# A change to a kernel

A Trainium2 kernel in Tile. Each change is traced through the code before it is run; then its result is given, and at the end why.

## The inputs

From the reference program:

~~~python
D_MODEL = 1024
BATCH = 1
SEQ = 256
DEPTH = 1
D_MIX = D_MODEL
HEAD_DIM = 64
RET_WIDTH = D_MIX // 2
SB_WIDTH = D_MIX - RET_WIDTH
N_RET_HEADS = RET_WIDTH // HEAD_DIM
N_SB_HEADS = SB_WIDTH // HEAD_DIM
RET_CHUNK = 128
SB_BLOCK = 128
ROPE_BASE = 10000.0
IN_COLS = 4 * RET_WIDTH + 3 * SB_WIDTH
N_KEYS = 128
N_EXPERTS = N_KEYS * N_KEYS
PEER_HEADS = 8
PEER_TOPK = 16
PEER_QDIM = 256
PEER_HALF = PEER_QDIM // 2
PEER_BLOCK = 128
EPS = 1e-6
N_ATTN_HEADS = 8
N_KV_GROUPS = 2
HEADS_PER_GROUP = N_ATTN_HEADS // N_KV_GROUPS
ATTN_WIDTH = N_ATTN_HEADS * HEAD_DIM
CONV_WIDTH = D_MODEL - ATTN_WIDTH
KV_WIDTH = N_KV_GROUPS * HEAD_DIM
N_BRANCH = 3
CMP_BLOCK = 32
CMP_STRIDE = 16
CMP_HIDDEN = 4 * HEAD_DIM
SEL_BLOCK = 64
SEL_TOPK = 16
WINDOW = 512
Q_BLOCK = 128
CONV_K = 3
D_FF = 4 * D_MODEL
IN_WIDTH = ATTN_WIDTH + 6 * KV_WIDTH + N_BRANCH * N_ATTN_HEADS + 3 * CONV_WIDTH
NEG = -1e30
FORCE_BONUS = 1e4
_drawn_inputs = setup_inputs
def setup_inputs(seed=0):
    out = dict(first_inputs(seed))
    for name, value in second_inputs(seed + 1).items():
        if name != "x":
            out[name + "_2"] = value
    return out
def setup_inputs(seed=0):
    import zlib
    import numpy as np
    out = dict(_drawn_inputs(seed))
    spreads = {}
    factors = {'g_mix_norm_2': 3.368,
     'g_q_2': 8.0,
     'g_k_2': 8.0,
     'b_cmp1_2': 8.0,
     'b_cmp2_2': 38.911,
     'g_out_2': 4.856,
     'g_ffn_norm_2': 4.425}
    for name, (base, spread) in spreads.items():
        noise = np.random.default_rng([zlib.crc32(name.encode()), seed]).standard_normal(out[name].shape)
        drawn = base * np.exp(spread * noise) if base else spread * noise
        out[name] = __import__('jax').numpy.asarray(drawn.astype(out[name].dtype))
    for name, factor in factors.items():
        out[name] = (out[name] * factor).astype(out[name].dtype)
    return out
~~~

## The kernel

This version passes the check below. Parts that the changes do not touch are left out, as marked.

~~~python
from contextlib import ExitStack
import numpy as np
import concourse.bass as bass
import concourse.tile as tile
from concourse import mybir
F32 = mybir.dt.float32
F32R = mybir.dt.float32r
BF16 = mybir.dt.bfloat16
I32 = mybir.dt.int32
U16 = mybir.dt.uint16
AF = mybir.ActivationFunctionType
OP = mybir.AluOpType
AX = mybir.AxisListType
PSUM = bass.MemoryType.PSUM
P = 128
T = 256
D = 1024
KT = 8
# ... lines 19 to 33 left out
def interleave(*streams):
    gens = [[e[0], e[1], e[2] if len(e) > 2 else 0.0] for e in streams]
    while gens:
        gens.sort(key=lambda e: e[2])
        e = gens[0]
        try:
            e[2] += (next(e[0]) or 1.0) / e[1]
        except StopIteration:
            gens.remove(e)
class Core:
# ... lines 44 to 50 left out
    def pool(self, name, bufs=1, space=None, stack=None):
        kw = {"reuse_waits": "tile"} if space is None else {"space": space, "reuse_waits": "tile"}
        return (stack or self.ctx).enter_context(self.tc.tile_pool(name=name, bufs=bufs, **kw))
    def unit(self, ap, n=1024):
        nc = self.nc
        st = self.wst.tile([P, 1024], F32, tag="wst", name="wst")
        nc.sync.dma_start(st[:, :n], ap)
        hi = self.whi.tile([P, 1024], F32R, tag="whi", name="whi")
        self.last_hi = nc.scalar.activation(hi[:, :n], st[:, :n], AF.Copy)
        lo = self.wlo.tile([P, 1024], F32R, tag="wlo", name="wlo")
        nc.vector.tensor_tensor(lo[:, :n], st[:, :n], hi[:, :n], OP.subtract)
        return hi, lo
    def raw_unit(self, ap, n=1024):
        st = self.wst.tile([P, 1024], F32, tag="wst", name="wst")
        self.nc.sync.dma_start(st[:, :n], ap)
        return st
    def mm3(self, ps, w, x, order=range(KT)):
        self.mm3s([(ps, w)], x, order)
    def mm3s(self, items, x, order=range(KT), shared=False):
# ... lines 70 to 72 left out
        for n, k in enumerate(order):
            s = slice(k * P, (k + 1) * P)
            for e, (ps, (wh, wl)) in enumerate(items):
                first = n == 0 and not (shared and e)
# ... lines 77 to 79 left out
    def feed(self, k, gain, ms, sq, acc=None):
# ... lines 81 to 94 left out
    def after(self, later, earlier):
        self.tc.add_manual_dep(later.ins, earlier.ins.name,
                               mybir.DependencyInfo(mybir.DependencyClass.NoSync, mybir.DependencyReason.DATA), reason="table set")
# ... lines 98 to 115 left out
        r, t = tiles or [pool.tile([P, n], F32, tag=tag + x, name=tag + x) for x in "rt"]
# ... lines 117 to 122 left out
    def colsum(self, ps, sq, ntiles, w=None):
# ... lines 124 to 136 left out
    def setup(self):
# ... lines 138 to 145 left out
        self.hh = act.tile([P, KT, T], F32R, name="hh")
        self.hl = act.tile([P, KT, T], F32R, name="hl")
# ... lines 148 to 150 left out
        self.ident, self.blk, self.iota = (self.cst[:, n * P:(n + 1) * P] for n in range(3))
# ... lines 152 to 157 left out
    def load_x(self):
        src = self.a["xT"].rearrange("p (k t) -> p k t", k=KT)
# ... lines 160 to 164 left out
    def block1(self):
        nc, a = self.nc, self.a
        with ExitStack() as st:
# ... lines 168 to 177 left out
            NS = 32
# ... lines 179 to 181 left out
            def ada(n, npe):
                src = a["ada"][n].rearrange("p (k c) -> p k c", k=KT)
                ws = []
                for k in (0, 4):
                    ws.append(p1.tile([P, 4, 512], F32, tag="ada", name="ada", bufs=4))
                    nc.sync.dma_start(ws[-1], src[:, k:k + 4, :])
                w = [ws[k // 4][:, k % 4, :] for k in range(KT)]
                acc = tm.tile([P, 512], F32, tag="adacc", name="adacc")
# ... lines 190 to 202 left out
            def ada1(k, w, NPE):
                acc = tm.tile([P, 256], F32, tag="adacc", name="adac1")
# ... lines 205 to 217 left out
            hh, hl = self.hh, self.hl
# ... lines 219 to 223 left out
            for nm, quarter in (("sin", 0.0), ("cos", 0.25)):
# ... lines 225 to 229 left out
                rest = 2 * np.pi
                src = ang
                for bits in (6, 14, 22):
# ... lines 233 to 235 left out
                    src = r
# ... lines 237 to 255 left out
            def fetch(k):
                w = p1.tile([P, KT, 256], F32, tag="ada", name="ada1", bufs=4)
                nc.sync.dma_start(w, a["ada1"][k].rearrange("p (k c) -> p k c", k=KT))
                ada1(k, w, NP[k])
                wqk[k] = self.unit(a["wqk"][k])
            fetch(0)
            for k in range(KT):
                if k + 1 < KT:
                    fetch(k + 1)
                wh, wl = wqk[k]
# ... lines 266 to 305 left out
            def proj_v(base, dst):
                for half in range(2):
                    pss = [pj.tile([P, T], F32, tag="pj", name="pv") for _ in range(2)]
                    for part in range(2):
                        wh, wl = self.unit(a["win"][base + 2 * half + part])
                        for tt in range(2):
                            for k in range(4):
                                kk = 4 * part + k
                                xs = slice(tt * P, (tt + 1) * P)
                                ws = slice(k * 256, (k + 1) * 256)
# ... lines 316 to 335 left out
            def proj_g():
                for b in range(2):
                    for ps in pair_unit(8 + 2 * b):
                        if ps is not None:
                            nc.scalar.activation(rg[:, 2 * b:2 * b + 2, :], ps, AF.Copy)
# ... lines 341 to 345 left out
            def scores(z, k, q, m, e):
                s = slice(64 * e, 64 * e + 64)
                nc.tensor.matmul(z[:, 0:256], k[s, m, 0:P], q[s, m, :], start=True, stop=False, skip_group_check=True)
                nc.tensor.matmul(z[:, 256:384], k[s, m, P:T], q[s, m, P:T], start=False, stop=False, skip_group_check=True)
            def pv(y, v, w, m):
                for e in range(2):
                    hs = slice((2 * m + e) * 64, (2 * m + e) * 64 + 64)
                    o = y[64 * e:64 * e + 64, :]
                    nc.tensor.matmul(o, v[:, 0, hs], w[:, e, 0:256], start=True, stop=False, skip_group_check=True)
                    nc.tensor.matmul(o[:, P:T], v[:, 1, hs], w[:, e, 256:384], start=False, stop=True, skip_group_check=True)
            def stick():
                for m in range(4):
                    z = scp.tile([P, 2, 512], F32, tag="sc", name="z")
                    for e in range(2):
                        scores(z[:, e, :], sk, sqn, m, e)
                        nc.tensor.matmul(z[:, e, 0:P], identb, mskb, start=False, stop=False, skip_group_check=True)
                        nc.tensor.matmul(z[:, e, 256:384], identb, mskb, start=False, stop=True, skip_group_check=True)
                    yield
                    zz = z[:, :, 0:384]
                    ab = tm.tile([P, 2, 384], F32, tag="skab", name="skab")
                    nc.scalar.activation(ab, zz, AF.Abs)
                    self.act_le(ab, ab, AF.Exp, scale=-1.0)
                    self.act_le(ab, ab, AF.Ln, bias=1.0)
                    nls = ab
                    nc.vector.scalar_tensor_tensor(nls, zz, 0.0, ab, OP.max, OP.add)
                    yield
                    for e in range(2):
                        nc.tensor.matmul(z[:, e, 0:256], ntri, nls[:, e, 0:256], start=False, stop=False, skip_group_check=True)
                        nc.tensor.matmul(z[:, e, P:T], self.nones, nls[:, e, 256:384], start=False, stop=False, skip_group_check=True)
                        nc.tensor.matmul(z[:, e, 256:384], ntri, nls[:, e, 256:384], start=False, stop=True, skip_group_check=True)
# ... lines 376 to 380 left out
                    nc.scalar.activation(ysb[:, m, :], y[:, :T], AF.Copy)
                    yield
            def reten():
                for m in range(4):
# ... lines 385 to 392 left out
                    nc.scalar.activation(yrt[:, m, :], y[:, :T], AF.Copy)
# ... lines 394 to 396 left out
            def chain(*gs):
                for g in gs:
                    yield from g
# ... lines 400 to 407 left out
            def stick_norm():
                mixed[1] = [p1.tile([P, 4, T], F32R, tag=t, name="mixs" + t) for t in ("sk", "sqn")]
                mh, ml = mixed[1]
                for b in range(2):
# ... lines 412 to 420 left out
                    nc.scalar.activation(mh[:, sl, :], yn, AF.Copy)
                    nc.vector.tensor_tensor(ml[:, sl, :], yn, mh[:, sl, :], OP.subtract)
                    yield
            def ret_norm():
# ... lines 425 to 427 left out
                for b in range(2):
# ... lines 429 to 440 left out
                    ycs.append(yc)
                    yield
                self.lnexp(self.act_other(rg, rg, AF.Silu))
                for b in range(2):
                    sl = slice(2 * b, 2 * b + 2)
                    nc.vector.tensor_tensor(ycs[b], ycs[b], rg[:, sl, :], OP.mult)
                    nc.scalar.activation(mh[:, sl, :], ycs[b], AF.Copy)
                    nc.vector.tensor_tensor(ml[:, sl, :], ycs[b], mh[:, sl, :], OP.subtract)
# ... lines 449 to 452 left out
            def wout(half):
                last = half == 0
                if last:
                    ms2.append(psm.tile([P, 512], F32, tag="ms", name="ms2"))
                for pr in range(4):
                    ws = self.unit(a["wout"][4 * half + pr])
                    pss = pj.tile([P, 2, T], F32, tag="pj", name="po")
                    for e in range(2):
                        w = [x.rearrange("p (k c) -> p k c", k=4)[:, :, e * P:(e + 1) * P] for x in ws]
# ... lines 462 to 471 left out
                    yield
            SH = (0.9,1.4,0.235)
            S2 = (1.21,3.0,0.495)
            X = (2,6,12)
            interleave((chain(proj_v(16, sv), proj_r(False), proj_r(True), proj_v(12, rv)), SH[0]),
                       (chain(proj_s(False, pqk[1]), proj_s(True, pqk[0]), stick(), stick_norm()), SH[1]), (rest_ada(0, X[0]), SH[2], X[1]), (load_dec(), 1.0, X[2]))
            interleave((chain(proj_g(), wout(1)), S2[0]), (chain(reten(), ret_norm()), S2[1]), (rest_ada(X[0], 6), S2[2]))
            nc.vector.scalar_tensor_tensor(sc2, self.mod[:, 32:40], 1.0, self.cols("n2"), OP.add, OP.mult)
            for _ in wout(0):
                pass
            self.dump("ysb", ysb)
            self.dump("yrt", yrt)
            ms = ms2[0]
            self.dump("x1", self.xT)
            r2 = self.rsqrt(tm, ms[:, :T], 1.0 / D, T, "nm")
            self.norm_split(self.xT, range(KT), sc2, self.mod[:, 24:32], hh, hl, tm, r2)
# ... lines 488 to 507 stand in the diff
                off[0] += w
                return v if dt == F32 else v.bitcast(dt)[:, :n]
            subk = scratch(2048).rearrange("p (h k) -> p h k", h=16)
            nc.sync.dma_start(subk, a["subk"].rearrange("p (h k) -> p h k", h=16))
            S = [scratch(2048).rearrange("p (h k) -> p h k", h=16) for _ in range(2)]
            vals = [scratch(256).rearrange("p (h s k) -> p h s k", h=8, s=2) for _ in range(2)]
            idxu = [scratch(256, U16).rearrange("p (h s k) -> p h s k", h=8, s=2) for _ in range(2)]
            idxb = [scratch(256, BF16).rearrange("p (h s k) -> p h s k", h=8, s=2) for _ in range(2)]
            cand = scratch(8 * 136).rearrange("p (h c) -> p h c", h=8)
            tmp = [scratch(256) for _ in range(2)]
            best = [scratch(128).rearrange("p (h k) -> p h k", h=8) for _ in range(2)]
            bcu = [scratch(128, U16).rearrange("p (h k) -> p h k", h=8) for _ in range(2)]
            qu = scratch(128, U16).rearrange("p (h k) -> p h k", h=8)
            pf, pt = [scratch(128).rearrange("p (h k) -> p h k", h=8) for _ in range(2)]
            ab = [scratch(128, BF16).rearrange("p (h k) -> p h k", h=8) for _ in range(2)]
            sm = scratch(16)
            eq = scratch(2048, BF16).rearrange("p (h k a) -> p h k a", h=8, k=16)
            abx = scratch(2048, BF16).rearrange("p (h k a) -> p h k a", h=8, k=16)
# ... lines 526 to 545 stand in the diff
                    state["downs"] = j + 1
                    yield
            def queries():
                def scores(hp):
                    q = qry[hp % 2]
                    sp = gps.tile([P, 512], F32, tag="g", name="sp")
                    for tt in range(2):
                        nc.tensor.matmul(sp[:, tt * P:(tt + 1) * P], q[:, tt * P:(tt + 1) * P], subk[:, hp, :], start=True, stop=True)
                    for tt in range(2):
                        nc.scalar.activation(S[tt][:, hp, :], sp[:, tt * P:(tt + 1) * P], AF.Copy)
                first = []
                for hp in range(2):
                    first.append((dps.tile([P, T], F32, tag="d", name="qp"), self.unit(a["wq"][hp])))
                self.mm3s(first, h)
                for hp in range(16):
                    if hp < 2:
                        ps = first[hp][0]
                    else:
                        w = self.unit(a["wq"][hp])
                        ps = dps.tile([P, T], F32, tag="d", name="qp")
                        self.mm3(ps, w, h)
                    nc.scalar.activation(qry[hp % 2], ps, AF.Copy)
                    if hp:
# ... lines 569 to 579 stand in the diff
                nc.vector.match_replace(t, v[:, 0:8], src, -3.0e38)
                nc.vector.max(v[:, 8:16], t)
                nc.vector.max_index(ix[:, 8:16], v[:, 8:16], t)
            def softmax(tt):
                g = ijg[tt][2].rearrange("p (h k) -> p h k", h=8)
                self.after(nc.scalar.activation(g, g, AF.Exp), self.last_hi)
# ... lines 586 to 645 stand in the diff
                    gv = gp.rearrange("p t j -> p j t")
                    n = state["downs"]
                    ts = slice(4 * b, 4 * b + 4)
                    if n:
                        nc.vector.tensor_tensor(G[:, :n, ts], G[:, :n, ts], gv[:, :n, :], OP.mult)
                    if n < NS:
                        nc.scalar.activation(G[:, n:, ts], gv[:, n:, :], AF.Copy)
                    state["batches"] = b + 1
# ... lines 654 to 660 stand in the diff
                    return ah, al
# ... lines 662 to 672 stand in the diff
                    cur, nxt = nxt, split(j + 1)
# ... lines 674 to 680 stand in the diff
            def take(g, n):
                for _ in range(n):
                    try:
                        next(g)
                    except StopIteration:
                        return
                    yield
# ... lines 688 to 701 stand in the diff
                for n in range(8):
                    w = self.raw_unit(a["adag"][n]).rearrange("p (k c) -> p k c", k=KT)
                    acc = tm.tile([P, P], F32, tag="B", name="adacc", bufs=4)
                    nc.vector.tensor_scalar(acc, w[:, 0, :], self.silu_c[:, 0:1], None, OP.mult)
                    for k in range(1, KT):
                        nc.vector.scalar_tensor_tensor(acc, w[:, k, :], self.silu_c[:, k:k + 1], acc, OP.mult, OP.add)
                    ps = gps.tile([P, 512], F32, tag="g", name="adaps2")
# ... lines 709 to 715 stand in the diff
            for c in range(8):
                nc.vector.scalar_tensor_tensor(self.xT[:, c, :], y[c], self.mod[:, 40 + c:41 + c], self.xT[:, c, :], OP.mult, OP.add)
                self.feed(c, self.cols("gmix"), ms[:, :T], sq[c % 2])
            self.dump("x2", self.xT)
            r = self.rsqrt(None, ms[:, :T], 1.0 / D, T, "", [self.rb, Gf[:, 2 * T:3 * T]])
    def block2(self, peer=True):
        nc, a = self.nc, self.a
        hh, hl = self.hh, self.hl
        h = (hh, hl)
        with ExitStack() as st:
            p2 = self.pool("p2", 1, stack=st)
            tm = self.pool("p2t", 2, stack=st)
            pj = self.pool("p2pj", 2, PSUM, st)
            scp = self.pool("p2sc", 1, PSUM, st)
            psm = self.pool("p2ms", 2, PSUM, st)
            albf = p2.tile([P, 8, T], F32, name="albf")
            nc.sync.dma_start(albf, a["alb"].rearrange("p (h k) -> p h k", h=8))
# ... lines 733 to 735 left out
            nc.vector.tensor_copy(identb, self.ident)
# ... lines 737 to 742 left out
            rows = p2.tile([30, 576], F32, name="rows")
            nc.sync.dma_start(rows, a["rows"].broadcast_to([30, 576]))
# ... lines 745 to 753 left out
            if not peer:
# ... lines 755 to 759 left out
                self.rsqrt(None, ms[:, :T], 1.0 / D, T, "", [self.rb, tm.tile([P, T], F32, tag="fnt", name="fnt")])
# ... lines 761 to 765 left out
            for tt in range(2):
                nc.tensor.transpose(tp[:, tt * P:(tt + 1) * P], rb[:, tt * P:(tt + 1) * P], self.ident)
# ... lines 768 to 771 left out
            def head_norm(raw, n):
# ... lines 773 to 776 left out
                return self.rsqrt(tm, ms[:, :n], 1.0 / 64, n, f"rh{n}_")
            blkt = [p2.tile([P, 16, 2, 15], F32, name=f"blk{v}") for v in range(2)]
            bsp = [[p2.tile([P, 16, 30], F32R, name=f"blk{x}{v}") for x in "hl"] for v in range(2)]
# ... lines 780 to 783 left out
            def single(u):
                w = self.unit(a["win2"][u])
                ps = pj.tile([P, 512], F32, tag="pj", name="pj2")
                self.mm3(ps[:, :T], w, h)
                return ps[:, :T]
            def raw_kv():
                pss = [pj.tile([P, 512], F32, tag="pj", name="pj2")[:, :T] for _ in range(2)]
                self.mm3s([(pss[v], self.unit(a["win2"][v])) for v in range(2)], h)
                yield
                for v in range(2):
                    raw = tm.tile([P, T], F32, tag="kraw", name="kcraw")
                    nc.vector.tensor_tensor(raw, pss[v], rb, OP.mult)
                    R = tm.tile([P, 2, P], F32, tag="R", name="R")
                    src = raw.rearrange("p (t r) -> p r t", r=2)
                    for g in range(2):
                        for r in range(2):
                            nc.scalar.activation(R[64 * r:64 * r + 64, g, :], src[64 * g:64 * g + 64, r, :], AF.Copy)
                    bh, bl = bsp[v]
                    Rv = R.rearrange("p g (n q) -> p q g n", q=8)
                    for u in range(2):
                        nc.vector.tensor_tensor(blkt[v][:, 8 * u:8 * u + 8], Rv[:, :, :, u:u + 15],
                                                pe[:, 16 * v + 8 * u:16 * v + 8 * u + 8].unsqueeze(2).unsqueeze(3).broadcast_to([P, 8, 2, 15]), OP.add)
                    b = blkt[v].rearrange("p q g n -> p q (g n)")
                    nc.scalar.activation(bh, b, AF.Copy)
                    nc.vector.tensor_tensor(bl, b, bh, OP.subtract)
# ... lines 809 to 827 left out
            def values():
                pss = [pj.tile([P, 512], F32, tag="pj", name="pv2") for _ in range(2)]
                for k0, n in ((0, 3), (3, 3), (6, 2)):
                    wh, wl = self.unit(a["vg"][:, k0 * 280:(k0 + n) * 280], n * 280)
                    for tt in range(2):
                        for k in range(n):
                            kk = k0 + k
                            xs, ws = slice(tt * P, (tt + 1) * P), slice(k * 280, (k + 1) * 280)
                            o = pss[tt][:, :280]
                            nc.tensor.matmul(o, hh[:, kk, xs], wh[:, ws], start=(kk == 0), stop=False)
                            nc.tensor.matmul(o, hh[:, kk, xs], wl[:, ws], start=False, stop=False)
                            nc.tensor.matmul(o, hl[:, kk, xs], wh[:, ws], start=False, stop=(kk == 7))
# ... lines 840 to 863 left out
            def compress():
                hp = scp.tile([P, 512], F32, tag="cmp", name="hdn", bufs=2)
                for v in range(2):
                    bh, bl = bsp[v]
                    for q0 in range(0, 16, 4):
                        wh, wl = self.unit(a["w1"][:, (v * 16 + q0) * 256:(v * 16 + q0 + 4) * 256])
# ... lines 870 to 915 left out
            def cmp_probs():
                sp = scp.tile([P, 2, 4, 30], F32, tag="cmp", name="scm", bufs=2)
# ... lines 918 to 958 left out
            def attention():
                for r in range(4):
                    o = psm.tile([P, 512], F32, tag="ms", name="ops")
                    for tt in (0, 1) if r < 3 else (1, 0):
                        nk = P * (tt + 1)
                        for g in range(2):
                            hd = 4 * g + r
# ... lines 966 to 983 left out
                            pt = scp.tile([P, 4, P], F32, tag="cmp", name="pt", bufs=2)
# ... lines 985 to 1006 left out
            def chain(*gs):
                for g in gs:
                    yield from g
            go = self.cols("gout")
            mix = [[p2.tile([P, 4, T], F32R, name=f"mix{b}{x}") for x in "hl"] for b in range(2)]
# ... lines 1012 to 1027 left out
            def wo(half):
                mh, ml = mix[half]
                last = half == 0
                if last:
                    ms4.append(psm.tile([P, 512], F32, tag="ms", name="ms4"))
                for pr in range(4):
                    ws = self.unit(a["wo"][4 * half + pr])
                    pss = pj.tile([P, 2, T], F32, tag="pj", name="po2")
                    w = [[x.rearrange("p (k c) -> p k c", k=4)[:, :, e * P:(e + 1) * P] for x in ws] for e in range(2)]
                    for k, e in [(k, e) for k in range(4) for e in range(2)] if pr == 0 else [(k, e) for e in range(2) for k in range(4)]:
                        first = k == 0 and (pr > 0 or e == 0)
                        nc.tensor.matmul(pss[:, e, :], w[e][0][:, k], mh[:, k, :], start=first, stop=False, skip_group_check=True)
                        nc.tensor.matmul(pss[:, e, :], w[e][0][:, k], ml[:, k, :], start=False, stop=False, skip_group_check=True)
                        nc.tensor.matmul(pss[:, e, :], w[e][1][:, k], mh[:, k, :], start=False, stop=(k == 3), skip_group_check=True)
                    sl = slice(2 * pr, 2 * pr + 2)
                    t = tm.tile([P, 2, T], F32, tag="wot", name="wot")
                    if not last:
                        nc.vector.tensor_tensor(t, pss, rmix[half].unsqueeze(1).broadcast_to([P, 2, T]), OP.mult)
# ... lines 1046 to 1054 left out
            B = (1.5,9.9,2.0,4,1)
            for g in (keys(), raw_kv(), queries(), values()):
                for _ in g:
                    pass
            interleave((chain(conv(), wo(1)), B[0]), (attention(), B[1], B[3]),
                       (chain(compress(), cmp_probs(), cmp_transpose(), cmp_values()), B[2], B[4]))
            self.dump("att", att)
            self.dump("cv", cv)
            for _ in wo(0):
# ... lines 1064 to 1066 left out
            self.rsqrt(None, ms[:, :T], 1.0 / D, T, "", [rb, tm.tile([P, T], F32, tag="fnt", name="fnt")])
            nc.vector.tensor_tensor(rb, rb, rb, OP.mult)
        rb = self.rb
        with ExitStack() as st:
            tm = self.pool("p3t", 3, stack=st)
            ups = self.pool("p3u", 3, PSUM, st)
            yps = self.pool("p3y", 1, PSUM, st)
# ... lines 1074 to 1077 left out
            def up(f, ps=None):
                if ps is None:
                    w = self.unit(a["wup"][f])
                    ps = ups.tile([P, 512], F32, tag="u", name="fu")
                    self.mm3(ps[:, :T], w, h)
# ... lines 1083 to 1088 left out
                nc.scalar.activation(sh, sq, AF.Copy)
                nc.vector.tensor_tensor(sl, sq, sh, OP.subtract)
                pend[f] = (sh, sl)
            def down(fs):
                ws = [self.unit(a["wdn"][f]) for f in fs]
                for d in range(8):
                    s = slice(d * P, (d + 1) * P)
                    for f, (wh, wl) in zip(fs, ws):
                        sh, sl = pend[f]
                        nc.tensor.matmul(y[d], wh[:, s], sh, start=(f == 0 and d % 2 == 0), stop=False, skip_group_check=True)
                        nc.tensor.matmul(y[d], wh[:, s], sl, start=False, stop=False, skip_group_check=True)
                        nc.tensor.matmul(y[d], wl[:, s], sh, start=False, stop=(f == NF - 1), skip_group_check=True)
            pss = [ups.tile([P, 512], F32, tag="u", name="fu") for _ in range(2)]
            self.mm3s([(pss[f][:, :T], self.unit(a["wup"][f])) for f in range(2)], h)
            for f in range(2):
                up(f, pss[f])
            for f in range(2, NF):
                up(f)
                down([f - 2])
            down([NF - 2, NF - 1])
            o = self.out.rearrange("p (k t) -> p k t", k=KT)
            for b in range(4):
                t = tm.tile([P, 2, T], F32, tag="fin", name="fin")
                sl = slice(2 * b, 2 * b + 2)
                nc.vector.tensor_tensor(t, yb[b], rb.unsqueeze(1).broadcast_to([P, 2, T]), OP.mult)
# ... lines 1114 to 1128 left out
def _kxm(w):
    k, m = w.shape
    return w.reshape(k // P, P, m // P, P).transpose(2, 1, 0, 3).reshape(m // P, P, k)
def _colv(v):
    return v.reshape(-1, P).T
def constants():
    i = np.arange(P)
    blk = (i[:, None] // 64 == i[None, :] // 64)
    cst = np.concatenate([np.eye(P), blk, np.broadcast_to(i, (P, P))], axis=1).astype(np.float32)
# ... lines 1138 to 1145 left out
    cst1 = np.concatenate([-(i[:, None] >= i[None, :]).astype(np.float32), perm, msk], axis=1).astype(np.float32)
# ... lines 1147 to 1149 left out
    dec = np.concatenate([dec0, dec0[:, :, :P]], axis=2).transpose(1, 0, 2).reshape(P, 8 * 384).astype(np.float32)
    slope = 2.0 ** -(np.arange(8) + 1.0)
    dist = (P + i)[:, None] - np.arange(T)[None, :]
    alb = np.where(dist >= 0, -slope[:, None, None] * dist, NEG).transpose(1, 0, 2).reshape(P, 8 * T).astype(np.float32)
    cd = (np.arange(T).reshape(2, P)[:, :, None] - (np.arange(15) * 16 + 31)[None, None, :]).transpose(1, 0, 2)
# ... lines 1155 to 1158 left out
    return {"invf": np.tile(inv, 4).reshape(P, 1), "cst": cst, "cst1": cst1, "dec": dec, "alb": alb, "cmb": cm.reshape(P, 240).astype(np.float32)}
def layouts(i):
# ... lines 1161 to 1163 left out
    o["xT"] = f("x").reshape(T, 8, P).transpose(2, 1, 0).reshape(P, 8 * T)
    hperm = [0, 4, 1, 5, 2, 6, 3, 7]
    attn_cols = np.concatenate([np.arange(64) + 64 * hd for hd in hperm])
    gout = np.concatenate([f("g_out_2")[:512][attn_cols], f("g_out_2")[512:]])
    pe = f("pe_cmp_2").reshape(2, 16, 2, 64).transpose(2, 3, 0, 1).reshape(P, 32)
    tile2 = lambda v: np.tile(v, 2).reshape(P, 1)
    o["cols"] = np.concatenate([
        _colv(f("c")), _colv(f("norm1_gain")), _colv(f("norm2_gain")), _colv(f("ada_b")), _colv(f("ret_norm_gain")),
        tile2(f("sb_q_gain")), tile2(f("sb_k_gain")), tile2(f("sb_out_gain")),
        _colv(f("g_mix_norm_2")), _colv(f("g_ffn_norm_2")), tile2(f("g_q_2")),
        np.concatenate([tile2(f("g_k_2")[b]) for b in range(3)], axis=1), _colv(gout),
        f("conv_w_2").reshape(3, 4, P).transpose(2, 0, 1).reshape(P, 12), tile2(f("b_cmp2_2")[0]), o.pop("invf")], axis=1)
    o["pe"] = pe
    o["pos"] = i["positions"].reshape(1, T)
    o["ada1"] = f("ada_w")[:, :2048].reshape(8, P, 2, 8, P).transpose(3, 1, 0, 2, 4).reshape(8, P, 2048)
    o["ada"] = f("ada_w")[:, 2048:5120].reshape(8, P, 6, 512).transpose(2, 1, 0, 3).reshape(6, P, 4096)
    o["adag"] = _kxm(f("ada_w")[:, 5120:])
    w = f("w_in")
    s = lambda b: w[:, 512 * b:512 * b + 512]
    vt = lambda m: m.reshape(2, 4, P, 2, 256).transpose(3, 0, 2, 1, 4).reshape(4, P, 1024)
    o["wqk"] = w[:, 2048:3072].reshape(8, P, 1024)
    o["win"] = np.concatenate([_kxm(s(0)), _kxm(s(1)), _kxm(s(3)), vt(s(2)), vt(s(6))])
    o["wout"] = f("w_out").reshape(2, 4, P, 4, 256).transpose(0, 3, 2, 1, 4).reshape(8, P, 1024)
    o["wq"] = _kxm(f("peer_w_query"))
# ... lines 1188 to 1193 stand in the diff
                                _kxm(w[:, 1304:1816]), _kxm(w[:, 1816:2328]), _kxm(w[:, 2328:2840])])
    vg = np.concatenate([kv(3), kv(5), w[:, 1280:1304]], axis=1)
    o["vg"] = vg.reshape(8, P, 280).transpose(1, 0, 2).reshape(P, 2240)
    o["w1"] = f("w_cmp1_2").reshape(2, 16, P, 256).transpose(2, 0, 1, 3).reshape(P, 8192)
    o["w2"] = f("w_cmp2_2").reshape(2, 2, P, 64).transpose(2, 0, 1, 3).reshape(P, 256)
    o["rows"] = np.concatenate([f("b_cmp1_2").reshape(512), f("b_cmp2_2")[1]]).reshape(1, 576)
    o["wo"] = np.concatenate([f("w_o_2")[:512][attn_cols], f("w_o_2")[512:]]).reshape(2, 4, P, 4, 256).transpose(0, 3, 2, 1, 4).reshape(8, P, 1024)
    o["wup"] = _kxm(f("w_up_2"))
    o["wdn"] = f("w_down_2").reshape(32, P, 1024)
    return {k: np.ascontiguousarray(v) for k, v in o.items()}
def kernel(**inputs):
    import concourse.bacc as _bacc
    from concourse.bass_utils import run_bass_kernel_spmd as _run
    nc = _bacc.Bacc("TRN2", target_bir_lowering=False, num_devices=1)
    arrays, aps = {}, {}
    for name, v in layouts(inputs).items():
        arrays["in_" + name] = v
        aps[name] = nc.dram_tensor("in_" + name, v.shape, mybir.dt.from_np(v.dtype), kind="ExternalInput").ap()
    out = nc.dram_tensor("out_0", (P, KT * T), F32, kind="ExternalOutput").ap()
# ... lines 1213 to 1215 left out
    got = np.asarray(r.results[0]["out_0"])
    return got.reshape(P, KT, T).transpose(2, 1, 0).reshape(1, T, D)
~~~

## The check

Each version is built for the chip and then run in the instruction-level simulator with its race detector on. The run must end, and the outputs must be finite and agree with the reference within bounds. A version can fail by a data race, a semaphore race, a deadlock, NaN or inf, wrong values, a read of memory that it has not written, or a refusal by the build. The simulator fills memory that was never written with NaN and refuses most reads of bytes that still belong to an earlier tile. Tile gives a tile its slot at its first write; tiles of one tag take their slots in the order in which the code first writes them, while other ready work may be reordered; a deadlock over slots is found when the kernel is built. The race detector takes semaphore waits and drains, with what follows from them, as order. Queue order serves between TensorE's matmuls and transposes, except in the row-tile case below; on another engine it does not order a compute instruction's write after an earlier compute instruction's read, whatever the distance. It also counts as data races, when nothing orders them, two engines on one PSUM bank and 32-partition quadrant, reads included; two matmuls from different row tiles of one tiling mode into one bank and quadrant; and two Pool instructions in which different Q7 cores both read or both write the same 16 partitions, the cores being counted from each operand's start partition. A wait on an engine's compute instruction covers its earlier compute instructions. Most reads of SBUF or PSUM bytes last written under another tensor's name are refused, padding included.

## Change 1, to the kernel above

~~~diff
--- before.py
+++ after.py
@@ -488,20 +488,25 @@
             self.dump("h2", hh.bitcast(F32) if "h2" in self.dbg else None)
     def peer(self):
         nc, a = self.nc, self.a
+        TS, TD = 64, T - 64
+        R = P // TS
+        NG = P // R
         h = (self.hh, self.hl)
+        hd = (self.hh[:, :, TS:], self.hl[:, :, TS:])
         with ExitStack() as st:
             pg = self.pool("pg", 1, stack=st)
             tm = self.pool("pgt", 2, stack=st)
+            rows = self.pool("pgr", 5, stack=st)
             yps = self.pool("pgy", 1, PSUM, st)
             dps = self.pool("pgd", 2, PSUM, st)
             gps = self.pool("pgg", 2, PSUM, st)
             NS = 128
-            G = pg.tile([P, NS, T], F32, name="G")
+            G = pg.tile([P, NS, TD], F32, name="G")
             Gf = G.rearrange("p j t -> p (j t)")
             yb = [yps.tile([P, 2, T], F32, name=f"y{b}") for b in range(4)]
             y = [yb[d // 2][:, d % 2, :] for d in range(8)]
-            J0 = 76
-            off = [J0 * T]
+            J0 = 60
+            off = [J0 * TD]
             def scratch(n, dt=F32):
                 w = n if dt in (F32, I32) else (n + 1) // 2
                 v = Gf[:, off[0]:off[0] + w]
@@ -526,20 +531,64 @@
             iob = scratch(16, BF16)
             qry = [scratch(T) for _ in range(2)]
             ijg = [[scratch(128) for x in range(3)] for tt in range(2)]
-            assert off[0] <= NS * T, off[0]
+            assert off[0] <= NS * TD, off[0]
             nc.vector.tensor_copy(iob, self.iota[:, :16])
             ijgT = [pg.tile([P, T], F32, name=f"ijgT{x}") for x in range(3)]
+            xs = pg.tile([P, D], F32, name="xs")
+            acc = pg.tile([P, D], F32, name="acc")
+            identr = pg.tile([P, P], F32R, name="identr")
+            sel = pg.tile([P, TS], F32, name="sel")
+            rowf = pg.tile([P, NG], F32, name="rowf")
+            rowi = pg.tile([P, NG], I32, name="rowi")
+            sgt = pg.tile([P, NG], F32, name="sgt")
+            sact = pg.tile([P, NG], F32, name="sact")
+            def token_rows():
+                nc.vector.tensor_copy(identr, self.ident)
+                nc.vector.tensor_tensor(sel, self.ident[:, 0:TS], self.ident[:, TS:2 * TS], OP.add)
+                for b in range(2):
+                    ps = gps.tile([P, 512], F32, tag="g", name="xsp")
+                    for k in range(4):
+                        for x in range(2):
+                            w = (self.hh, self.hl)[x][:, 4 * b + k, 0:TS].unsqueeze(1).broadcast_to([P, R, TS])
+                            nc.tensor.matmul(ps[:, k * P:(k + 1) * P], w, identr, start=(k == 0 and x == 0), stop=(x == 1), skip_group_check=True)
+                    nc.scalar.activation(xs[:, b * 512:(b + 1) * 512], ps, AF.Copy)
+            def slots(dst, src):
+                for r in range(R):
+                    nc.scalar.activation(dst[r * TS:(r + 1) * TS, :], src[0:TS, r * NG:(r + 1) * NG], AF.Copy)
+            def row_index():
+                w = tm.tile([P, P], F32, tag="B", name="rowx", bufs=4)
+                nc.vector.scalar_tensor_tensor(w[:TS], ijg[0][1][:TS], float(P), ijg[0][0][:TS], OP.mult, OP.add)
+                slots(rowf, w)
+                nc.vector.tensor_copy(rowi, rowf)
+            def fetch(name, g):
+                u = rows.tile([P, D], F32, tag="row", name="row")
+                nc.gpsimd.indirect_dma_start(out=u, out_offset=None, in_=a[name], in_offset=bass.IndirectOffsetOnAxis(ap=rowi[:, g:g + 1], axis=0))
+                return u
+            def sparse():
+                for g in range(NG):
+                    u = fetch("downr", g)
+                    nc.vector.scalar_tensor_tensor(u, u, 1.0, xs, OP.mult, OP.mult, accum_out=sact[:, g:g + 1])
+                    yield
+                nc.scalar.activation(sact, sact, AF.Gelu)
+                nc.vector.tensor_tensor(sact, sact, sgt, OP.mult)
+                for g in range(NG):
+                    u = fetch("upr", g)
+                    if g == 0:
+                        nc.vector.tensor_scalar(acc, u, sact[:, 0:1], None, OP.mult)
+                    else:
+                        nc.vector.scalar_tensor_tensor(acc, u, sact[:, g:g + 1], acc, OP.mult, OP.add)
+                    yield
             def downs(js, state):
                 for j in js:
                     w = self.unit(a["down"][j])
-                    ps = dps.tile([P, T], F32, tag="d", name="dn")
-                    self.mm3(ps, w, h)
+                    ps = dps.tile([P, T], F32, tag="d", name="dn")[:, :TD]
+                    self.mm3(ps, w, hd)
                     b = 4 * state["batches"]
                     if b == 0:
                         nc.scalar.activation(G[:, j, :], ps, AF.Gelu)
                     else:
-                        t = tm.tile([P, T], F32, tag="gel", name="gel", bufs=1)
-                        if b < T:
+                        t = tm.tile([P, TD], F32, tag="gel", name="gel", bufs=1)
+                        if b < TD:
                             nc.scalar.activation(G[:, j, b:], ps[:, b:], AF.Gelu)
                         self.last_gelu = nc.scalar.activation(t[:, :b], ps[:, :b], AF.Gelu)
                         nc.vector.tensor_tensor(G[:, j, :b], G[:, j, :b], t[:, :b], OP.mult)
@@ -569,11 +618,7 @@
                         scores(hp - 1)
                     yield
                 scores(15)
-            def tops():
-                for hp in range(16):
-                    for tt in range(2):
-                        top16(S[tt][:, hp, :], vals[tt][:, hp // 2, hp % 2, :], idxu[tt][:, hp // 2, hp % 2, :], tmp[tt][:, :128])
-                        yield
+                token_rows()
             def top16(src, v, ix, t):
                 nc.vector.max(v[:, 0:8], src)
                 nc.vector.max_index(ix[:, 0:8], v[:, 0:8], src)
@@ -586,60 +631,67 @@
                 nc.vector.tensor_reduce(sm[:, :8], g, AX.X, OP.add)
                 nc.vector.reciprocal(sm[:, 8:16], sm[:, :8])
                 nc.vector.tensor_tensor(g, g, sm[:, 8:16].unsqueeze(2).broadcast_to([P, 8, 16]), OP.mult)
+                if tt == 0:
+                    slots(sgt, ijg[0][2])
                 tp = gps.tile([P, 512], F32, tag="g", name="tp")
                 for x in range(3):
                     nc.tensor.transpose(tp[:, x * P:(x + 1) * P], ijg[tt][x], self.ident)
                     nc.scalar.activation(ijgT[x][:, tt * P:(tt + 1) * P], tp[:, x * P:(x + 1) * P], AF.Copy, scale=-1.0 if x == 0 else 1.0)
-            def select():
-                for tt in range(2):
-                    nc.vector.tensor_copy(idxb[tt], idxu[tt])
-                    v1, v2 = vals[tt][:, :, 0, :], vals[tt][:, :, 1, :]
-                    nc.vector.tensor_tensor(cand[:, :, 0:16], v1[:, :, 0:1].broadcast_to([P, 8, 16]), v2, OP.add)
-                    nc.vector.tensor_tensor(cand[:, :, 16:136].rearrange("p h (a b) -> p h a b", a=15),
-                                            v1[:, :, 1:16].unsqueeze(3).broadcast_to([P, 8, 15, 8]),
-                                            v2[:, :, 0:8].unsqueeze(2).broadcast_to([P, 8, 15, 8]), OP.add)
-                    yield 1.4
-                    for hd in range(8):
-                        top16(cand[:, hd], best[tt][:, hd, :], bcu[tt][:, hd, :], tmp[tt][:, :136])
-                        if tt and hd == 4:
-                            softmax(0)
-                        yield
-                    nc.vector.tensor_copy(pf, bcu[tt])
-                    nc.vector.tensor_scalar(qu, pf, 8.0, 0.0, OP.subtract, OP.max)
-                    nc.vector.tensor_scalar(qu, qu, 3, None, OP.logical_shift_right)
-                    nc.vector.tensor_copy(ab[0], qu)
-                    nc.vector.tensor_scalar(pt, ab[0], 1.0, 8.0, OP.min, OP.mult)
-                    nc.vector.scalar_tensor_tensor(pf, ab[0], -8.0, pf, OP.mult, OP.add)
-                    nc.vector.tensor_tensor(ab[1], pf, pt, OP.subtract)
-                    yield
-                    for s in range(2):
-                        if s == 0:
-                            yield 3.0
-                        self.after(nc.scalar.activation(abx, ab[s].unsqueeze(3).broadcast_to([P, 8, 16, 16]), AF.Copy), self.last_hi)
-                        nc.vector.tensor_tensor(eq, abx,
-                                                iob.unsqueeze(1).unsqueeze(1).broadcast_to([P, 8, 16, 16]), OP.is_equal)
-                        yield 2.2
-                        nc.vector.tensor_tensor(eq, eq, idxb[tt][:, :, s, :].unsqueeze(2).broadcast_to([P, 8, 16, 16]), OP.mult)
-                        for w in (8, 4, 2):
-                            nc.vector.tensor_tensor(eq[:, :, :, :w], eq[:, :, :, :w], eq[:, :, :, w:2 * w], OP.add)
-                        nc.vector.tensor_tensor(ijg[tt][s].rearrange("p (h k) -> p h k", h=8), eq[:, :, :, 0], eq[:, :, :, 1], OP.add)
-                        yield 2.4
-                    g = ijg[tt][2].rearrange("p (h k) -> p h k", h=8)
-                    nc.vector.tensor_tensor(g, best[tt], best[tt][:, :, 0:1].broadcast_to([P, 8, 16]), OP.subtract)
-                    if tt:
-                        yield 1.0
-                        softmax(1)
-                        yield
+            def retrieve(tt):
+                for hp in range(16):
+                    top16(S[tt][:, hp, :], vals[tt][:, hp // 2, hp % 2, :], idxu[tt][:, hp // 2, hp % 2, :], tmp[tt][:, :128])
+                    yield
+                    if tt and hp == 3:
+                        softmax(0)
+                nc.vector.tensor_copy(idxb[tt], idxu[tt])
+                v1, v2 = vals[tt][:, :, 0, :], vals[tt][:, :, 1, :]
+                nc.vector.tensor_tensor(cand[:, :, 0:16], v1[:, :, 0:1].broadcast_to([P, 8, 16]), v2, OP.add)
+                nc.vector.tensor_tensor(cand[:, :, 16:136].rearrange("p h (a b) -> p h a b", a=15),
+                                        v1[:, :, 1:16].unsqueeze(3).broadcast_to([P, 8, 15, 8]),
+                                        v2[:, :, 0:8].unsqueeze(2).broadcast_to([P, 8, 15, 8]), OP.add)
+                yield 1.4
+                for hd_ in range(8):
+                    top16(cand[:, hd_], best[tt][:, hd_, :], bcu[tt][:, hd_, :], tmp[tt][:, :136])
+                    yield
+                nc.vector.tensor_copy(pf, bcu[tt])
+                nc.vector.tensor_scalar(qu, pf, 8.0, 0.0, OP.subtract, OP.max)
+                nc.vector.tensor_scalar(qu, qu, 3, None, OP.logical_shift_right)
+                nc.vector.tensor_copy(ab[0], qu)
+                nc.vector.tensor_scalar(pt, ab[0], 1.0, 8.0, OP.min, OP.mult)
+                nc.vector.scalar_tensor_tensor(pf, ab[0], -8.0, pf, OP.mult, OP.add)
+                nc.vector.tensor_tensor(ab[1], pf, pt, OP.subtract)
+                yield
+                for s in range(2):
+                    if s == 0:
+                        yield 3.0
+                    self.after(nc.scalar.activation(abx, ab[s].unsqueeze(3).broadcast_to([P, 8, 16, 16]), AF.Copy), self.last_hi)
+                    nc.vector.tensor_tensor(eq, abx,
+                                            iob.unsqueeze(1).unsqueeze(1).broadcast_to([P, 8, 16, 16]), OP.is_equal)
+                    yield 2.2
+                    nc.vector.tensor_tensor(eq, eq, idxb[tt][:, :, s, :].unsqueeze(2).broadcast_to([P, 8, 16, 16]), OP.mult)
+                    for w in (8, 4, 2):
+                        nc.vector.tensor_tensor(eq[:, :, :, :w], eq[:, :, :, :w], eq[:, :, :, w:2 * w], OP.add)
+                    nc.vector.tensor_tensor(ijg[tt][s].rearrange("p (h k) -> p h k", h=8), eq[:, :, :, 0], eq[:, :, :, 1], OP.add)
+                    yield 2.4
+                if tt == 0:
+                    row_index()
+                g = ijg[tt][2].rearrange("p (h k) -> p h k", h=8)
+                nc.vector.tensor_tensor(g, best[tt], best[tt][:, :, 0:1].broadcast_to([P, 8, 16]), OP.subtract)
+                if tt:
+                    yield 1.0
+                    softmax(1)
+                    yield
             def gates(state):
                 iT, jT, gT = ijgT
-                for b in range(T // 4):
+                for b in range(TD // 4):
                     gp = gps.tile([P, 4, P], F32, tag="g", name="gp")
                     A = tm.tile([P, 4, P], F32, tag="A", name="A", bufs=3)
                     for q in range(4):
-                        nc.scalar.activation(A[:, q, :], self.iota, AF.Abs, bias=iT[:, 4 * b + q:4 * b + q + 1])
+                        t = TS + 4 * b + q
+                        nc.scalar.activation(A[:, q, :], self.iota, AF.Abs, bias=iT[:, t:t + 1])
                     nc.scalar.activation(A, A, AF.Relu, bias=1.0, scale=-1.0)
                     for q in range(4):
-                        t = 4 * b + q
+                        t = TS + 4 * b + q
                         B = tm.tile([P, P], F32, tag="B", name="B", bufs=4)
                         nc.vector.tensor_scalar(B, self.iota, jT[:, t:t + 1], gT[:, t:t + 1], OP.is_equal, OP.mult)
                         nc.tensor.matmul(gp[:, q, :], A[:, q, :], B, start=True, stop=True)
@@ -654,7 +706,7 @@
                     yield
             def ups(js):
                 def split(j):
-                    aa = tm.tile([P, 2, T], F32R, tag="A", name="aa", bufs=3)
+                    aa = tm.tile([P, 2, TD], F32R, tag="A", name="aa", bufs=3)
                     ah, al = aa[:, 0, :], aa[:, 1, :]
                     nc.scalar.activation(ah, G[:, j, :], AF.Copy)
                     nc.vector.tensor_tensor(al, G[:, j, :], ah, OP.subtract)
@@ -662,11 +714,12 @@
                 def products(js, ds, ws, acts):
                     for d in ds:
                         s = slice(d * P, (d + 1) * P)
+                        o = y[d][:, TS:]
                         for j, (wh, wl), (ah, al) in zip(js, ws, acts):
                             first = j == 0 and d % 2 == 0
-                            nc.tensor.matmul(y[d], wh[:, s], ah, start=first, stop=False, skip_group_check=True)
-                            nc.tensor.matmul(y[d], wh[:, s], al, start=False, stop=False, skip_group_check=True)
-                            nc.tensor.matmul(y[d], wl[:, s], ah, start=False, stop=(j == NS - 1), skip_group_check=True)
+                            nc.tensor.matmul(o, wh[:, s], ah, start=first, stop=False, skip_group_check=True)
+                            nc.tensor.matmul(o, wh[:, s], al, start=False, stop=False, skip_group_check=True)
+                            nc.tensor.matmul(o, wl[:, s], ah, start=False, stop=(j == NS - 1), skip_group_check=True)
                 tail = js[-2:]
                 nxt = split(js[0])
                 for j in js[:-2]:
@@ -674,7 +727,10 @@
                     products([j], range(8), [self.unit(a["up"][j])], [cur])
                     yield
                 acts = [nxt, split(tail[1])]
-                products(tail, range(8), [self.unit(a["up"][j]) for j in tail], acts)
+                ws = [self.unit(a["up"][j]) for j in tail]
+                for d in range(8):
+                    nc.tensor.matmul(y[d][:, :TS], acc[:, d * P:(d + 1) * P], sel, start=False, stop=True, skip_group_check=True)
+                products(tail, range(8), ws, acts)
                 yield
             state = {"downs": 0, "batches": 0}
             dn = downs(range(NS), state)
@@ -688,14 +744,15 @@
             def chain(*gs):
                 for g in gs:
                     yield from g
-            self.cfg = {"sel": 44, "gate": 80}
+            self.cfg = {"sel": 44, "gate": 80, "rows": 50}
             qs = queries()
             for _ in take(qs, 2):
                 pass
-            interleave((chain(qs, take(dn, self.cfg["sel"])), 14.0 + self.cfg["sel"]), (chain(tops(), select()), 80.0))
+            interleave((chain(qs, take(dn, self.cfg["sel"])), 14.0 + self.cfg["sel"]), (chain(retrieve(0), retrieve(1)), 80.0))
             for x in range(3):
                 self.dump(f"ijgT{x}", ijgT[x])
-            interleave((take(dn, self.cfg["gate"]), float(self.cfg["gate"])), (gates(state), 64.0))
+            sp = sparse()
+            interleave((take(dn, self.cfg["gate"]), float(self.cfg["gate"])), (gates(state), 48.0), (take(sp, self.cfg["rows"]), float(self.cfg["rows"])))
             rest = NS - state["downs"]
             def gate2():
                 o = COL["adab"][0]
@@ -709,7 +766,7 @@
                     nc.tensor.matmul(ps[:, :P], acc, self.ones, start=True, stop=True)
                     nc.vector.tensor_tensor(self.mod[:, 40 + n:41 + n], ps[:, 0:1], self.col[:, o + 40 + n:o + 41 + n], OP.add)
                     yield
-            interleave((dn, float(max(rest, 1))), (ups(range(NS)), float(NS)), (gate2(), 16.0))
+            interleave((dn, float(max(rest, 1))), (chain(take(sp, 2 * NG), [1]), 2.0 * NG - self.cfg["rows"]), (ups(range(NS)), float(NS) + 4), (gate2(), 16.0))
             sq = [Gf[:, n * T:(n + 1) * T] for n in range(2)]
             ms = gps.tile([P, 512], F32, tag="g", name="ms3")
             self.lnexp(self.last_gelu)
@@ -1188,6 +1245,8 @@
     o["subk"] = f("peer_sub_keys").reshape(16, P, P).transpose(2, 0, 1).reshape(P, 2048)
     o["down"] = f("peer_down").reshape(P, P, 8, P).transpose(1, 3, 2, 0).reshape(P, P, 1024)
     o["up"] = f("peer_up").reshape(P, P, 1024).transpose(1, 0, 2)
+    o["downr"] = f("peer_down").reshape(P, P, 1024).transpose(1, 0, 2).reshape(P * P, 1024)
+    o["upr"] = o["up"].reshape(P * P, 1024)
     w = f("w_in_2")
     kv = lambda b: w[:, 512 + 128 * b:640 + 128 * b]
     o["win2"] = np.concatenate([_kxm(kv(0)), _kxm(kv(1)), _kxm(kv(2)), _kxm(kv(4)), _kxm(w[:, :512][:, attn_cols]),
~~~

### Trace

**1. The hunks in order.**
- Head of `peer`: TS=64, TD=192, R=2, NG=64. There is a sliced `hd`, a pool `pgr` with 5 slots, G at [P,128,192], and J0=60.
- Tiles `xs`, `acc`, `identr`, `sel`, `rowf`, `rowi`, `sgt`, `sact` are added, with `token_rows`, `slots`, `row_index`, `fetch`, `sparse`. `downs` is narrowed to 192 columns.
- `queries` ends with `token_rows()`, which uses PSUM tag `g`.
- `retrieve(tt)` replaces `tops` and `select`. `softmax(0)` fills `sgt`.
- `gates` runs 48 batches and takes tokens from 64 on.
- `ups` writes `y[d][:, TS:]`. Its tail adds a matmul of `acc` and `sel` into `y[d][:, :TS]`.
- The schedule gains the stream `sp`, and the divisor of `ups` becomes 132.
- `layouts` gains `downr` and `upr`.

**2. Does the scratch still fit in G?** It starts at 60*192 = 11520 and the limit is 24576, so 13056 words are free. The uses are subk 2048, S 4096, vals 512, idxu 256, idxb 256, cand 1088, tmp 512, best 256, bcu 128, qu 64, pf/pt 256, ab 128, sm 16, eq 1024, abx 1024, iob 8, qry 512, ijg 768. They total 12952, and the assert holds at 24472. The first `downs` stretch writes j=0..43, below 60. Later stretches overwrite scratch only after `retrieve` has been traced, and `rowi`, `sgt` and `ijgT` are tiles outside G.

**3. SBUF space.** G shrinks by 128*64*4 = 32 KiB. Additions per partition are 20 KiB of rows, 8 KiB for `xs` and `acc`, 512 B, 256 B and four times 256 B, about 29.8 KiB. The total falls.

**4. `token_rows`.** The stationary operand is `hh[:, 4b+k, 0:64]` repeated twice, so output row m holds token m%64, and `identr` keeps the features in place. At k=0, x=0 `start` clears the bank. Then x=1 adds at the same columns, while k=1, x=0 finds its bits clear and overwrites. That is the zero-region rule of the Trainium skill's page "PSUM — Partial Sum Buffer". Both operands are F32R and `identr` is written first. All four column blocks are written before the Copy reads them.

**5. Row indices.** `row_index` forms 128*ijg[0][1] + ijg[0][0], that is 128j+i. `downr` is `reshape(P, P, 1024).transpose(1, 0, 2)`, so row 128j+i is expert (i,j), and `upr` comes from the same order. Only w[:64] is written and `slots` reads only `src[0:TS]`. Both `s` trips for tt=0 precede the call. The largest index is 16383, exact in fp32. The negative sign sits only on `ijgT[0]`, which is not used here.

**6. `sgt`.** `softmax(0)` runs in `retrieve(1)` after hp=3. g for tt=0 is written at the end of `retrieve(0)`, and `slots(sgt, ...)` follows the normalisation. `sact` gets each column from one `accum_out` before its Gelu. The Trainium skill does not say how that instruction forms its accumulation; nothing printed contradicts a sum.

**7. `gates` and `downs`.** For b=0, t=64..67 goes to G columns 0..3. For b=47, t=252..255 goes to columns 188..191. When batches=48, b=192 equals TD, `if b < TD` is skipped, and t[:, :192] is fully written. G[:, n:] below J0 and above gets gate data before `downs` multiplies it. No hole is left.

**8. PSUM y.** At j=0 and even d, `first` clears the whole bank for all quadrants. The later `acc` matmul with `start=False` lands in columns :64 of each half, whose bits are still clear, so it overwrites. `sel` is 1 at rows t and t+64, so the two halves of slots are summed. All are full-array TensorE writes, so there is no row-tile conflict. Later reads of y[c] find all 256 columns written.

**9. Is `acc` complete when the tail of `ups` reads it?** Dependencies follow the order in which code is issued, so the generators must be run by hand. `interleave` picks the smallest e[2] and does `e[2] += (next(e[0]) or 1.0) / e[1]`; a larger divisor makes a stream advance sooner.
- The second interleave consumes 50 steps of `sp`: downr g=0..49. `downs` reaches 44+80 = 124, so `rest` = 4.
- Third interleave, `sp`: 14 downr steps, then 64 upr steps, 78 in all, with divisor 128-50 = 78. Step i runs at key i/78. Step 14 runs the Gelu and upr g=0, and step 77 runs upr g=63 at 0.987.
- `ups`: 126 yields come from `js[:-2]` with divisor 132. The 127th next, the tail, runs at key 126/132 = 0.9545.

**10. The crossing.** `sp` step 74 has key 0.9487 and runs before the tail. Step 75 has key 0.9615 and does not. When `ups` is picked at 0.9545, upr g=0..60 have been issued, while g=61, 62, 63 have not. The tail then emits `nc.tensor.matmul(y[d][:, :TS], acc[...], sel, start=False, ...)`.

**11. Could another stream hold `ups` back?** `dn` runs its four steps at 0, 0.25, 0.5, 0.75, and `gate2` holds nothing. Keys only choose the smallest, and no line tests whether `sp` is finished. The extra `[1]` in the chain follows the last `sp` step and delays nothing. Nor would the old divisor help: 126/128 = 0.984, still below 0.987.

**12. What the machine does.** The matmul reads `acc` after the write of g=60. The writes for g=61..63 are recorded as writes after that read and wait for it. There is no race, no NaN and no unwritten byte, but the contributions come too late. Columns 61..63 and 125..127 of the slot table drop out. These are ranks 13..15 of heads 3 and 7, six of 128 experts for each of tokens 0..63.

**13. Size.** These are the lowest softmax weights of two heads, so the loss is partial. The kernel carries hi/lo splits in three matmuls throughout, which suggests bounds tight against fp32. The second block then takes the damaged x2. The bound itself is not printed, and a loose one could hide this.

**14. Remaining places.** Five row slots rotate with one consumer each. The indirect DMA reads `rowi[:, g:g+1]`, already written. `sq` and the `rsqrt` scratch in Gf come after all G readers.

**15. Weighing.** Space, indices, PSUM bits and layouts close. The certain fault is the issue order at the tail: `acc` is consumed three groups early on every schedule. The forecast is finite but wrong values for the first 64 tokens, with a remaining chance that the bounds are wide enough.

Verdict before the run: it gives wrong values (chance of passing: 27 in 100).

### Result

The version was refused by the build.

~~~text
AssertionError: matmul: the stationary operand (lhsT) lowers to [[2048, 128], [0, 2], [1, 64]], which must be a [K, M] pattern with exactly one free dimension (got 3 dims including the partition dim); slice or rearrange lhsT so its free dims merge (the compiler back end: "RHS AP can only have one free dimension")
  line 40, in interleave: e[2] += (next(e[0]) or 1.0) / e[1]
  line 746, in chain: yield from g
  line 621, in queries: token_rows()
  line 553, in token_rows: nc.tensor.matmul(ps[:, k * P:(k + 1) * P], w, identr, start=(k == 0 and x == 0), stop=(x == 1), skip_group_check=True)
~~~

## Trying a fix

The build refuses the first matmul of `token_rows`: its stationary operand has the pattern [[2048, 128], [0, 2], [1, 64]]. 2048 is the row KT*T of `hh`. The pair [0, 2] is `unsqueeze(1).broadcast_to([P, R, TS])` with R=2, and [1, 64] is the slice 0:TS. A repeat of step 0 cannot merge with a run of 64, so two free dimensions remain where one is allowed. The line that sets `w` is at fault. A repair must still put tokens 0..63 on both halves of `xs`. With a plain 64-column operand the product fills `ps[:TS]`, and two copies, as in `slots`, repeat it; this needs no extra tile. Separately, steps 9 and 10 hold: the tail of `ups` reads `acc` before groups 61..63, so it must finish `sp` first.

~~~diff
--- before.py
+++ after.py
@@ -550,7 +550,8 @@
                     for k in range(4):
                         for x in range(2):
-                            w = (self.hh, self.hl)[x][:, 4 * b + k, 0:TS].unsqueeze(1).broadcast_to([P, R, TS])
-                            nc.tensor.matmul(ps[:, k * P:(k + 1) * P], w, identr, start=(k == 0 and x == 0), stop=(x == 1), skip_group_check=True)
-                    nc.scalar.activation(xs[:, b * 512:(b + 1) * 512], ps, AF.Copy)
+                            w = (self.hh, self.hl)[x][:, 4 * b + k, 0:TS]
+                            nc.tensor.matmul(ps[:TS, k * P:(k + 1) * P], w, identr, start=(k == 0 and x == 0), stop=(x == 1), skip_group_check=True)
+                    for r in range(R):
+                        nc.scalar.activation(xs[r * TS:(r + 1) * TS, b * 512:(b + 1) * 512], ps[:TS], AF.Copy)
             def slots(dst, src):
                 for r in range(R):
@@ -727,4 +728,6 @@
                     products([j], range(8), [self.unit(a["up"][j])], [cur])
                     yield
+                for _ in sp:
+                    pass
                 acts = [nxt, split(tail[1])]
                 ws = [self.unit(a["up"][j]) for j in tail]
~~~

The stationary operand now has one free dimension of 64. Both halves of `xs` are written from the 64 PSUM rows that the matmuls fill, and no unwritten row is read. Draining `sp` issues groups 61..63 before the matmul on `acc`; the later `take` then finds the generator finished and returns. No space is added. The remaining risks are the untested `accum_out`, the indirect DMA and the Gelu on `sact`, which the build had not reached. They leave passing likelier than not. Chance of passing: 70 in 100.

The patched version read memory that it had not written, or went out of bounds.

~~~text
RuntimeError: Attempt to read data for sbuf tensor G_2033 (id: 274) accessed memory that's potentially conflicting with
  - rg_606 (line 283, 
~~~

### A second try, on top of the first

The first fault is gone: the build passed, and another fault, which it hid, now shows. The message, cut after line 283, refuses a read of `G` over bytes still held by `rg_606`, so those bytes of `G` were never written. `S` is scratch in `G`. After `take(qs, 2)`, `queries` issues `scores(h)` at key (h-1)/58. The old `tops` stepped twice per hp and read `S` at h/40. `retrieve(0)` steps once and reads `S[0][:, hp, :]` at h/80. For h=4 the read comes at 0.050 and the write at 3/58, 0.0517; for h=15, 0.1875 against 0.241. The plain `yield` after the first `top16` set this off. A repair can restore the old pace while scores are still being produced; a weight of 2.0 for tt=0 does.

~~~diff
--- before.py
+++ after.py
@@ -642,5 +642,5 @@
                 for hp in range(16):
                     top16(S[tt][:, hp, :], vals[tt][:, hp // 2, hp % 2, :], idxu[tt][:, hp // 2, hp % 2, :], tmp[tt][:, :128])
-                    yield
+                    yield 1.0 if tt else 2.0
                     if tt and hp == 3:
                         softmax(0)
~~~

With weight 2.0 the reads of `S[0]` fall at h/40, never before the writes at (h-1)/58; `scores(0)` is issued by `take(qs, 2)`, and h=15 reads at 0.375 against 0.241. `retrieve(1)` starts later still. The stream now weighs about 95 against its divisor of 80 and so ends alone, which moves no `downs` onto the scratch. The row stage, with its gathers, `accum_out` and precision, may not have been compared yet and is the main risk. Chance of passing: 73 in 100.

The patched version passed the check.

The passing run confirms the three edits together: the new operand, the drained `sp` and the weight 2.0. The cut message names neither the scratch tile nor the line of the refused read; that it was `S[0]` rests on the count of keys, and the last run, which differs only in the weight, bears it out. The patch cures the faults for the check; it was not run on a chip. The drain was never tested alone, so the need for it rests on the count. The change stays whole; top-k over `S[0]` is issued at half the pace that the change gave it, which is the pace that it had in `tops`. A larger divisor for the `queries` stream could mend that too.

## Why change 1 failed

One rule decides the build: in a plain matmul such as this one (not DoubleRow), the stationary operand must lower to a [K, M] pattern with exactly one free dimension, after those of its free dims that can merge have merged. It comes from the message; no skill page is needed for it. Before the change the matmuls took plain slices such as `q[:, tt * P:(tt + 1) * P]` or `wh[:, s]`, which have that form.

A second rule decides the run after it. Tile takes a dependency from the order in which the code is issued, so a read issued ahead of its producer finds no write to wait for. `tops` was protected by yielding once per `tt`, two steps to each hp, and therefore stayed behind `scores`. `retrieve(0)` took one step to each hp with the divisor still 80, and overtook it.

The same rule covers `acc`: with writes still unissued, the tail of `ups` would take a partial sum. There the bytes are written, so neither NaN nor a refused read would mark it.

On a chip. The build refuses this version, so no program exists and nothing reaches a chip.

The trace in hindsight. Step 4 went wrong. It described the operand as "repeated twice" and checked dtype, write order and `start` flags, but never lowered `.unsqueeze(1).broadcast_to([P, R, TS])` to steps and counts. It assumed that a stationary operand may carry two free dimensions. Steps 12 and 15 then forecast finite but wrong values, which presumes a program that builds.

The second fault was missed as well. Step 9 ran the generators by hand, but only for the third `interleave`. The same count on the first one, `queries` against `retrieve(0)`, shows the early read of `S[0]`. So step 12's "no unwritten byte" did not hold for the version, and step 14 looked at other places.

The counts of steps 9 and 10 hold on the printed code. No run had the other two repairs without the drain of `sp`, so what that fault alone does to the outputs is not shown. The patched version has it mended.

To carry over. When a change passes a broadcast or sliced view as a matmul's stationary operand, write out its [step, count] pairs and check that the free dimensions merge into one. A step-0 repeat ahead of a step-1 run does not. When a change regroups a generator's yields, recount the keys of every `interleave` in which its reads must follow another stream's writes.
